# State-space block, then gated rotary attention block, with a final RMS norm

A Trainium2 kernel in Tile, and a series of changes to it. Each change is traced through the code, then its result is given.

The kernel walks a list of `units`, most of them a pair of 128-row slices of a weight block; `ORDER` begins with block B0 (units 0 to 7) and the `dt` block (unit 8). For most units SP loads raw weights, ACT and DVE split them into a high and a low float32r part, and PE accumulates three products per slice into a PSUM bank of tag `mm`. Many finished banks are scaled on ACT, turned by DVE and DMA copies, and handed to Python generators in `side`, which interleave convolution, state-space, norm and attention work with the matmuls. Tiles in pool `big` share named single slots `y0` to `y7` and `op`, and smaller tiles come from hand-kept slot lists. The kernel enters `tc.manual_schedule()`, while the framework supplies the waits for each tracked read and write.

## The inputs

The reference program's inputs, by name, type and shape:

~~~text
x: float32 [1, 256, 2048]
a_norm_g: float32 [1, 2048]
a_w_in: float32 [1, 2048, 10304]
a_conv_w: float32 [1, 4, 6144]
a_conv_b: float32 [1, 6144]
a_dt_bias: float32 [1, 64]
a_A_log: float32 [1, 64]
a_D: float32 [1, 64]
a_gnorm_g: float32 [1, 4096]
a_w_out: float32 [1, 4096, 2048]
kv_norm_g: float32 [2048]
w_kv: float32 [2048, 4096]
b_norm_g: float32 [1, 2048]
b_w_in: float32 [1, 2048, 4096]
b_w_out: float32 [1, 2048, 2048]
final_norm_g: float32 [2048]
~~~

## The kernel

This version passes the check below. Parts that the changes do not touch are left out, as marked.

~~~python
import math
from contextlib import ExitStack
import concourse.bass as bass
import concourse.tile as tile
from concourse import mybir
from concourse._compat import with_exitstack
from concourse.masks import make_identity
F32 = mybir.dt.float32
F32R = mybir.dt.float32r
I32 = mybir.dt.int32
AF = mybir.ActivationFunctionType
OP = mybir.AluOpType
P = 128
L = 256
D = 2048
DI = 4096
CONV = 6144
NIN = 10304
G = 8
NH = 16
NEG = -1.0e30
EPS = 1e-5
RAW_BUFS = 4
HI_BUFS = 5
LOOK = 3
MAIN_BANKS = 4
LAG = 1500.0
MARGIN = 750.0
MARGIN_PE = 3000.0
ORDER = "B0 d0 C0 x0 z0 x1 z1 z3 x2 B1 z2 x3 o0 o1 C1 x4 o2 z4 x5 z5 o3 x6 z6 o10 x7 o11 o12 o21 z7 o23 o13 o22 o20 p0 p1 p2 p3".split()
LOAD = 4700.0
WRITE = 5000.0
READ = 7000.0
CALM = 7000.0
STREAM = "z7"
LULL = 1500.0
CROSS = 180.0
class Slots:
    def __init__(self, pool, sizes, banks=None):
        self.pool, self.banks, self.held = pool, banks, {}
        self.shape = {t: shape for t, (shape, _) in sizes.items()}
        self.idle = {t: list(range(n)) for t, (_, n) in sizes.items()}
    def free(self, tag):
        return len(self.idle[tag])
    def make(self, tag, i):
        return self.pool.tile(self.shape[tag], F32, name=tag, tag=f"{tag}{i}", bufs=1)
    def take(self, tag):
        assert self.idle[tag], tag
        i = self.idle[tag].pop(0)
        t = self.make(tag, i)
        self.held[t.tensor.name, t.offset] = tag, i
        if self.banks is not None:
            self.banks.add(t.tensor.name)
        return t
    def give(self, key):
        tag, i = self.held.pop(key)
        self.idle[tag].append(i)
class Parts(Slots):
    def __init__(self, pool, tag, place, shape, n):
        super().__init__(pool, {tag: (shape, n)})
        self.place, self.n, self.tile = place, n, None
    def make(self, tag, i):
        if self.tile is None:
            rows, *cols = self.shape[tag]
            self.tile = self.pool.tile([rows, self.n, *cols], F32, name=tag, tag=self.place)
        return self.tile[:, i]
class Clock:
    def __init__(self):
        self.writes, self.reads, self.last, self.banks = {}, {}, 0.0, set()
    def part(self, a):
        if a.tensor.name in self.banks:
            return a.tensor.name, 0, 0
        row = a.ap[0][0]
        first = a.offset % row if row else a.offset
        return a.tensor.name, first, first + sum(step * (n - 1) for step, n in a.ap[1:])
    def after(self, log, part, engine):
        name, lo, hi = part
        return max([end + (engine.latency if by is engine else CROSS) for x, y, end, by in log.get(name, ())
                    if x <= hi and y >= lo], default=0.0)
    def put(self, log, part, end, engine):
        name, lo, hi = part
        log[name] = [e for e in log.get(name, ()) if e[0] < lo or e[1] > hi][-7:] + [(lo, hi, end, engine)]
class Paced:
    def __init__(self, clock, engine, cost, latency):
        self.clock, self.engine, self.cost, self.latency, self.ns = clock, engine, cost, latency, 0.0
    def __getattr__(self, name):
        call = getattr(self.engine, name)
        def run(out, *args, **kw):
            c = self.clock
            ins = [c.part(a) for a in (*args, *kw.values()) if isinstance(a, bass.AP)]
            to = c.part(out)
            start = max([self.ns, c.after(c.writes, to, self), c.after(c.reads, to, self)]
                        + [c.after(c.writes, i, self) for i in ins])
            self.ns = c.last = start + self.cost(name, out, args, kw)
            c.put(c.writes, to, self.ns, self)
            for i in ins:
                c.put(c.reads, i, self.ns, self)
            return call(out, *args, **kw)
        return run
class Side:
    def __init__(self, clock, engines):
        self.gens, self.clock, self.engines = [], clock, engines
    def add(self, gen, ready=None):
        self.gens.append([gen, ready, self.clock.last])
# ... lines 105 to 118 left out
    def some(self, most):
        PE = self.engines[0]
        for entry in list(self.gens):
            if most <= 0 or any(e.ns > PE.ns + LAG for e in self.engines):
                return
            if entry[2] <= PE.ns - (MARGIN_PE if getattr(entry[1], "pe", False) else MARGIN):
                most -= self.advance(entry)
    def step(self):
        return sum([self.advance(entry) for entry in list(self.gens)])
@with_exitstack
def trunk_kernel(ctx: ExitStack, tc: tile.TileContext, x, xT, params, heads, a_w_in, a_w_dt, a_w_out, w_kv, b_w_in,
# ... lines 130 to 132 left out
    def is_ap(v):
        return isinstance(v, bass.AP)
    def pe_cost(name, out, args, kw):
        n = math.prod(out.shape[1:])
        if name == "transpose":
            return n / 1.2
        if kw["rhs"].dtype == F32R:
            return n / 2.4 + 13.5
        return 4 * n / 2.4 * (0.56 if out.shape[0] == 64 else 1.02)
    def act_cost(name, out, args, kw):
        fixed = 50.0 if args[0].tensor.name in clock.banks else 93.0
        return math.prod(out.shape[1:]) / 1.2 + fixed + 94.0 * sum(
            is_ap(kw.get(k)) for k in ("scale", "bias", "accum_out"))
    def dve_cost(name, out, args, kw):
        n = max(math.prod(a.shape[1:]) for a in (out, *filter(is_ap, args)))
        scalars = {"tensor_scalar": args[1:3], "scalar_tensor_tensor": args[1:2]}.get(name, ())
        return n / 0.96 + 69.0 + 60.0 * sum(map(is_ap, scalars))
    PE = Paced(clock, nc.tensor, pe_cost, 0.0)
    ACT = Paced(clock, nc.scalar, act_cost, 143.0)
    DVE = Paced(clock, nc.vector, dve_cost, 127.0)
    POOL, SP = nc.gpsimd, nc.sync
    def dram(t, offset, ap):
        return bass.AP(tensor=t.tensor, offset=t.offset + offset, ap=ap)
    const = ctx.enter_context(tc.tile_pool(name="const", bufs=1))
    big = ctx.enter_context(tc.tile_pool(name="big", bufs=1))
    wts = ctx.enter_context(tc.tile_pool(name="wts", bufs=RAW_BUFS))
    hbm = ctx.enter_context(tc.tile_pool(name="hbm", bufs=1, space=bass.MemoryType.DRAM))
    psum = ctx.enter_context(tc.tile_pool(name="psum", bufs=1, space=bass.MemoryType.PSUM))
    scratch = ExitStack()
    work = scratch.enter_context(tc.tile_pool(name="ssd", bufs=2, reuse_waits="tile"))
    S = [Slots(work, {"T": ([P, 512], 2), "u": ([P, 4, L], 1), "xs": ([P, 4, L], 4), "xd": ([P, 2, 512], 1),
# ... lines 164 to 166 left out
    B = {}
    ctx.enter_context(tc.manual_schedule())
    side = Side(clock, [PE, ACT, DVE])
    def of(tag):
        return next(s for s in (banks, S[0], spare) if tag in s.shape)
    def can(*tags):
        def ready():
            return all(of(t).free(t) >= tags.count(t) for t in tags)
        ready.pe = "s" in tags
        return ready
    def take(tag):
        return of(tag).take(tag)
    freed = []
    def give(*tiles):
        for t in tiles:
            key = t.tensor.name, t.offset
            freed.append((next(s for s in (banks, S[0], spare) if key in s.held), key, clock.last))
    def settle(until):
        for f in [f for f in freed if f[2] <= until]:
            f[0].give(f[1])
            freed.remove(f)
    def force(until):
        settle(math.inf)
        hurry[0] = True
        while not until():
            assert side.step(), "side work waits for itself"
            settle(math.inf)
        hurry[0] = False
    def some(most):
        settle(PE.ns - MARGIN)
        side.some(most)
    def copied(t, begin=0.0, issue=700.0):
        copies[0] = max(PE.ns, copies[0], begin) + issue
        clock.put(clock.writes, clock.part(t), copies[0] + READ, POOL)
        return copies[0] + READ
    hurry = [False]
    quiet = [0.0]
    def lull(more=0.0):
        return hurry[0] or PE.ns >= quiet[0] + more
    def begun_now(begin=0.0):
        quiet[0] = max(PE.ns, quiet[0], begin) + LULL
    def make_room(tag):
        force(can(tag))
    blocks = []
    def block(w, n, ks, operand, form, evac, key):
        blocks.append(dict(w=w, n=n, ks=ks, operand=operand, form=form, evac=evac, key=key))
    units = []
    def lay_out():
        for b in blocks:
            ks = b["ks"][::16 if b["form"] == "dt" else 2]
            if b["form"] == "rows":
                units.extend([(b, k, None) for k in ks[:3]] + [(b, k, j) for j in (0, 1) for k in ks[3:]])
            else:
                units.extend((b, k, None) for k in ks)
        def late(first, n, m):
            i = next(i for i, u in enumerate(units) if u[0] is first)
            p, q = units[i:i + n], units[i + n:i + 2 * n]
            units[i:i + 2 * n] = p[:n - m] + q[:n - m] + p[n - m:] + q[n - m:]
        late(blocks[n_out], 4, 2)
        late(blocks[n_fin], 8, 2)
    RAW, HI, LO = {}, {}, {}
    loads, copies, ended = [0.0], [0.0], {}
    def load(u, half=None):
        if u >= len(units) or units[u][2] == 1:
            return
        b, k, _ = units[u]
        if b["form"] == "dt":
            t = wts.tile([P, 16, 64], F32, name="raw_dt", tag="raw")
            SP.dma_start(t.rearrange("p k c -> p (k c)"), b["w"])
        else:
            t = RAW[0] if half else wts.tile([P, 2, 512], F32, name="raw", tag="raw")
            if half is None:
                SP.dma_start(t.rearrange("p i c -> p (i c)"), b["w"][b["n"], k // 2])
            else:
                SP.dma_start(t[:, half, :], b["w"][b["n"], 0][:, half * 512:(half + 1) * 512])
        RAW[u] = t
        loads[0] = max(loads[0] + 1200.0, DVE.ns)
        clock.put(clock.writes, clock.part(t), loads[0] + LOAD, SP)
    def split(u):
        b, k, j = units[u]
        if j == 1:
            HI[u], LO[u] = HI.pop(("kept", k)), LO.pop(("kept", k))
            return lambda: None
        t = RAW.pop(u)
        if b["form"] == "dt":
            HI[u] = big.tile([P, 16, P], F32R, name="dtp", tag="y6")
            hi, lo = HI[u][:, :, :64], HI[u][:, :, 64:]
        else:
            hi = wts.tile([P, 2, 512], F32R, name="hi", tag="hi", bufs=HI_BUFS)
            lo = wts.tile([P, 2, 512], F32R, name="lo", tag="lo", bufs=HI_BUFS)
            HI[u], LO[u] = hi, lo
        if j == 0:
            HI["kept", k], LO["kept", k] = hi, lo
        ACT.ns = max(ACT.ns, ended.get(u - HI_BUFS, 0.0))
        if not u:
            def part(i):
                ACT.activation(hi[:, i, :], t[:, i, :], AF.Copy)
                DVE.tensor_sub(lo[:, i, :], t[:, i, :], hi[:, i, :].bitcast(F32))
            return part
        ACT.activation(hi, t, AF.Copy)
        return lambda: DVE.tensor_sub(lo, t, hi.bitcast(F32))
    accs, held = {}, []
    def bank(name):
        t = psum.tile([P, 512], F32, name=name, tag="mm", bufs=MAIN_BANKS)
        clock.banks.add(t.tensor.name)
        return t
    def products(u):
        b, k, row = units[u]
        acc = accs.setdefault(id(b), {})
        if b["form"] == "dt":
            ps, w = bank("ps_dt"), HI.pop(u)
            for i in range(16):
                if i == 6:
                    first_norm()
                    for acc, j in held:
                        blocks[0]["evac"](acc, j)
                PE.matmul(ps, lhsT=w[:, i, :], rhs=b["operand"](i), start=i == 0, stop=i == 15)
            b["evac"](ps)
            some(4)
            return
        hi, lo, k0, k1 = HI.pop(u), LO.pop(u), b["ks"][0], b["ks"][-1]
        last = k + 1 == k1
        rows = (0, 1) if row is None else (row,)
        for j in rows:
            if k == k0:
                acc[j] = bank("ps")
            for i in range(2):
                xo = b["operand"](k + i)
                first, end = k + i == k0, k + i == k1
                xh, xl = xo[:, j * P:(j + 1) * P], xo[:, L + j * P:L + (j + 1) * P]
                PE.matmul(acc[j], lhsT=xh, rhs=hi[:, i, :], start=first, stop=False)
                PE.matmul(acc[j], lhsT=xl, rhs=hi[:, i, :], start=False, stop=False)
                PE.matmul(acc[j], lhsT=xh, rhs=lo[:, i, :], start=False, stop=end)
                if not end:
                    some(2)
            if last and u == 7:
                held.append((acc[j], j))
            elif last:
                b["evac"](acc[j], j)
            if u < 8:
                next(prep, None)
            some(2)
    turned = [0]
    def turn(ps, t, rows=None):
        if rows is not None:
            ACT.activation(ps, ps, AF.Copy, scale=rows[:, t:t + 1])
        if t == 0:
            make_room("U")
            st["U"] = take("U")
            turned[0] += 1
            st["D"] = hbm.tile([L, 512], F32, name="turned", tag=f"D{turned[0] % 2}")
        make_room("T")
        T, U, D = take("T"), st["U"], st["D"]
        DVE.transpose(T.rearrange("p (q j l) -> p q j l", q=4, j=4), ps.rearrange("p (j q l) -> p q j l", q=4, j=4))
        SP.dma_start(D[t * P:(t + 1) * P, :], T)
        written = DVE.ns + WRITE
        freed.append((S[0], (T.tensor.name, T.offset), written))
        if t:
            for q in range(4):
                src = bass.AP(tensor=D.tensor, offset=D.offset + q * P, ap=[[512, 32], [32 * 512, 8], [1, P]])
                POOL.dma_start(U[32 * q:32 * q + 32].rearrange("p (b c) -> p b c", b=8), src)
            begun_now(written)
            return U, copied(U, written, 4 * 600.0)
        return U, None
    def by_channel(U):
        return U.rearrange("p (b j l) -> p j b l", b=8, j=4)
    def in_32s(a):
        return a.rearrange("p j (b l) -> p j b l", l=32)
    g_a = const.tile([P, 16], F32, name="g_a")
    nc.scalar.dma_start(g_a, params[:, :16])
    xt = [big.tile([P, 8, L], F32, name=f"xt{t}", tag=f"y{4 + t}") for t in range(2)]
    xv = x[0].rearrange("(t p) d -> p t d", p=P)
    def load_x(k, n):
        SP.dma_start(xt[k // 8][:, k % 8:k % 8 + n, :], xT[:, k:k + n, :])
    load_x(0, 1)
    ident = const.tile([P, P], F32, name="ident")
    make_identity(nc, ident)
    par = const.tile([P, 336], F32, name="par")
    dta = const.tile([64, 2], F32, name="dta")
    tri = const.tile([P, 384], F32, name="tri", tag="c0")
    POOL.memset(tri, 1.0)
    for c in (0, 256):
        POOL.affine_select(out=tri[:, c:c + P], in_=tri[:, c:c + P], compare_op=OP.is_ge, fill=0.0, base=0,
                           pattern=[[1, P]], channel_multiplier=-1)
    def rsqrt(t, count):
        v, h, y, a = (t[:, i, :] for i in range(4))
        DVE.tensor_scalar(v, v, 1.0 / count, EPS, op0=OP.mult, op1=OP.add)
        if DVE.ns > PE.ns:
            yield
        DVE.tensor_scalar(y.bitcast(I32), v.bitcast(I32), 1, None, op0=OP.logical_shift_right)
        DVE.tensor_scalar(h, v, -0.5, None, op0=OP.mult)
        if DVE.ns > PE.ns:
            yield
        DVE.tensor_scalar(y.bitcast(I32), y.bitcast(I32), -1, 0x5F3759DF, op0=OP.mult, op1=OP.add)
        if DVE.ns > PE.ns:
            yield
        for _ in range(3):
            DVE.tensor_mul(a, y, y)
            if DVE.ns > PE.ns:
                yield
            DVE.tensor_mul(a, a, h)
            if DVE.ns > PE.ns:
                yield
            DVE.scalar_tensor_tensor(y, a, 1.5, y, op0=OP.add, op1=OP.mult)
            if DVE.ns > PE.ns:
                yield
    def root(t, count):
        v, h, y, a = (t[:, i, :] for i in range(4))
        DVE.tensor_scalar(v, v, 1.0 / count, EPS, op0=OP.mult, op1=OP.add)
        ACT.activation(h, v, AF.Sqrt)
        DVE.reciprocal(y, h)
        DVE.tensor_mul(a, y, y)
        DVE.tensor_mul(a, a, v)
        DVE.tensor_scalar(a, a, -0.5, 1.5, op0=OP.mult, op1=OP.add)
        DVE.tensor_mul(y, y, a)
    ones = const.tile([P, 2], F32, name="ones")
    DVE.memset(ones[:, 0:1], 1.0)
    ACT.activation(ones[:, 1:2], ones[:, 0:1], AF.Sqrt)
    ss = const.tile([P, 2, 4], F32, name="ss")
    early = big.tile([P, 2, 1024], F32, name="early", tag="y0")
    DVE.memset(early[:, 0, 512:512 + P], 1.0)
    warm = take("s")
    def warm_up():
        w = early[:, 0, 512:512 + P]
        PE.matmul(warm.rearrange("p (a c) -> p a c", a=4), lhsT=w, rhs=w[:, None, :].to_broadcast([P, 4, P]),
                  start=True, stop=True)
    warm_up()
    warm_up()
    nt = const.tile([P, 4, 2], F32, name="r0")
    r0 = nt[:, 2, :]
    r0h = const.tile([P, 2], F32, name="r0h")
    def squares(h):
        total, s = early[:, 0, :512], early[:, 1, h % 2 * 512:(h % 2 + 1) * 512]
        v = xt[h // 4][:, h % 4 * 2:h % 4 * 2 + 2, :].rearrange("p k l -> p (k l)")
        ACT.activation(s if h else total, v, AF.Square)
        if h:
            DVE.tensor_add(total, total, s)
    def first_norm():
        p = take("s")
        for t in range(2):
            for i in range(2):
                PE.matmul(p[:, t:t + 1], lhsT=early[:, 0, i * L + t * P:i * L + (t + 1) * P], rhs=ones[:, 0:1],
                          start=i == 0, stop=i == 1)
        DVE.tensor_copy(nt[:, 0, :], p[:, 0:2])
        give(p)
        root(nt, D)
        DVE.tensor_scalar(r0h, r0, 0.5, None, op0=OP.mult)
    cbias, cw = par[:, 0:48], par[:, 112:304]
    g_gn, g_kv, g_b, Dv = par[:, 48:80], par[:, 80:96], par[:, 96:112], par[:, 304:336]
    negA = const.tile([64, 1], F32, name="negA")
    def parameters():
        ACT.activation(negA, dta[:, 1:2], AF.Exp)
        DVE.tensor_scalar(negA, negA, -1.0, None, op0=OP.mult)
    def operand(dst, v, gain):
        ACT.activation(dst[:, :L], v, AF.Copy, scale=gain)
        DVE.scalar_tensor_tensor(dst[:, L:], v, gain, dst[:, :L].bitcast(F32), op0=OP.mult, op1=OP.subtract)
    def operands(dst, v, n=L):
        ACT.activation(dst[:, :, :n], v, AF.Copy)
        DVE.tensor_sub(dst[:, :, n:], v, dst[:, :, :n].bitcast(F32))
    hT = big.tile([P, 16, 2 * L], F32R, name="hT", tag="op")
    yn = {}
    st = {}
    when = {}
    def h_gen():
        for k in range(16):
            operand(hT[:, k, :], xt[k // 8][:, k % 8, :], g_a[:, k:k + 1])
            st["h", k] = True
            yield
    def dt_evac(ps):
        w = big.tile([P, 5, L], F32, name="dtw", tag="y7")
        v, t, t2 = (w[0:64, i, :] for i in range(3))
        ACT.activation(t, ps[0:64, L:], AF.Copy)
        DVE.tensor_copy(t2, ps[64:128, :L])
        DVE.tensor_add(v, ps[0:64, :L], t)
# ... lines 441 to 443 left out
        for i in range(2):
            PE.transpose(p[:, i * P:(i + 1) * P], r0[:, i:i + 1].to_broadcast([P, P]), ident)
        DVE.tensor_mul(v, v, p[0:64])
        give(p)
        DVE.tensor_scalar(v, v, dta[:, 0:1], None, op0=OP.add)
        side.add(dt_gen(w))
    def dt_gen(w):
        u, m, e, s, s2 = (w[0:64, i, :] for i in range(5))
        DVE.scalar_tensor_tensor(m, u, -1.0, u, op0=OP.mult, op1=OP.min)
        yield
        ACT.activation(e, m, AF.Exp)
# ... lines 455 to 471 left out
        DVE.tensor_scalar(b, dt, negA, None, op0=OP.mult)
        POOL.memset(u, 1.0)
        yield
        DVE.tensor_tensor_scan(a, u, b, 0.0, OP.mult, OP.add)
        yield
        AC = hbm.tile([64, L], F32, name="AC")
        POOL.dma_start(AC, a)
        st["AC"] = AC
        b = w[:, 2, :]
        DVE.tensor_copy(b[64:128, :], a)
        DVE.tensor_copy(b[0:64, :], dt)
        yield DVE.ns + 3000.0
        yield can("s")
        p = take("s")[:, :L].rearrange("p (t c) -> p t c", t=2)
        for t in range(2):
            PE.transpose(p[:, t, :], b[:, t * P:(t + 1) * P], ident)
        yield
        dal = const.tile([P, 2, P], F32, name="dal", tag="c1")
        ACT.activation(dal, p, AF.Copy)
        give(p)
        st["dal"] = dal
    def conv_gen(U, there, c, key, group=None):
        yield there
        yield can("u", "xs")
        u, v = take("u"), take("xs")
        ACT.activation(in_32s(u), by_channel(U), AF.Copy)
        give(U)
        yield
        for j in range(4):
            k = 3 * 48 + c + j
            ACT.activation(v[:, j, :], u[:, j, :], AF.Identity, bias=cbias[:, c + j:c + j + 1], scale=cw[:, k:k + 1])
        for i in (1, 2, 3):
            yield
            for j in range(4):
                k = (3 - i) * 48 + c + j
                DVE.scalar_tensor_tensor(v[:, j, i:], u[:, j, :L - i], cw[:, k:k + 1], v[:, j, i:],
                                         op0=OP.mult, op1=OP.add)
        yield
# ... lines 510 to 517 left out
        U = u.rearrange("p j l -> p (j l)")
# ... lines 519 to 521 left out
        X = hbm.tile([P, 1024], F32, name="turned_x", tag=f"X{group % 2}")
# ... lines 523 to 537 left out
    def conv_evac(c, key, group=None):
        def evac(ps, t):
            U, there = turn(ps, t, r0)
            if t:
                side.add(conv_gen(U, there, c, key, group))
        return evac
    def cb_gen(q):
        B, C = st.pop(("B", q)), st.pop(("C", q))
        yield max(when["B", q], when["C", q])
        for j in range(4):
            yield can("s", "cb")
            p, cb = take("s")[:, :384], take("cb")
            PE.matmul(p[:, 0:256], lhsT=B[:, j, 0:P], rhs=C[:, j, :], start=True, stop=True)
# ... lines 551 to 556 left out
    def c_evac(q):
        base = conv_evac(40 + 4 * q, ("C", q))
        def evac(ps, t):
            base(ps, t)
            if t:
                side.add(cb_gen(q), lambda: ("B", q) in st and ("C", q) in st)
        return evac
    def em_gen(g, j):
        c = 4 * g + j
        E = take("em")
        AC = st["AC"]
        R = bass.AP(tensor=AC.tensor, offset=AC.offset + 2 * c * L, ap=[[0, P], [L, 2], [1, L]])
        POOL.dma_start(E[:, :, :L], R)
        begun_now()
        yield copied(E)
# ... lines 572 to 578 left out
        yield lambda: ("cb", g) in st
        DVE.tensor_mul(E, E, st["cb", g][:, None, :].to_broadcast([P, 2, 384]))
        st["em", g, j], when["em", g, j] = E, clock.last
        st["ems", g] = st.get(("ems", g), 0) + 1
        if st["ems", g] == 4:
            give(st["cb", g])
    def y_gen(g):
        yield lambda: ("xd", g) in st and st.get(("ems", g)) == 4
        yield max(when["xd", g], *(when["em", g, j] for j in range(4)))
        yield can("s", "s")
        xd, y = st["xd", g], st["xs", g]
        Q = []
        for i in (0, 2):
            q = take("s").rearrange("p (j l) -> p j l", j=2)
            Q.append(q)
            for j in (i, i + 1):
                E = st.pop(("em", g, j))
# ... lines 596 to 610 left out
        yield lambda: ("z", g) in st
        z = st["z", g]
        for i in (0, 2):
            v = y[:, i:i + 2, :].rearrange("p j (b l) -> p j b l", l=32)
            DVE.tensor_mul(v, v, by_channel(z)[:, i:i + 2])
            yield
        st["y", g] = y
        st["n", g] = 4
        if g not in (1, 3):
            give(z)
    def norm_gen(g):
        y = st.pop(("y", g))
        if g == 4:
            yield lambda: st.get(("n", 3)) == 4
        if g > 4:
            yield lambda: ("done", "o13" if g == 7 else "o3") in st
        s = big.tile([P, 4, L], F32, name="squares", tag=f"y{g % 5}")
        ACT.activation(s, y, AF.Square)
        yield
        DVE.tensor_add(s[:, 0:2, :], s[:, 0:2, :], s[:, 2:4, :])
        DVE.tensor_add(s[:, 0, :], s[:, 0, :], s[:, 1, :])
        yield can("s")
        p = take("s")[:, :L].rearrange("p (t c) -> p t c", t=2)
        for t in range(2):
            PE.transpose(p[:, t, :], s[:, 0, t * P:(t + 1) * P], ident)
        yield
        v = const.tile([P, 4, 2], F32, name=f"nt{g % 2}")
        DVE.tensor_reduce(v[:, 0, :], p, axis=mybir.AxisListType.X, op=OP.add)
        give(p)
        yield
        yield from rsqrt(v, 512)
        r = v[:, 2, :]
        yield can("s")
        R = take("s")[:, :L]
        for t in range(2):
            PE.transpose(R[:, t * P:(t + 1) * P], r[:, t:t + 1].to_broadcast([P, P]), ident)
        yield
        for j in range(4):
            DVE.scalar_tensor_tensor(y[:, j, :], y[:, j, :], g_gn[:, 4 * g + j:4 * g + j + 1], R,
                                     op0=OP.mult, op1=OP.mult)
        give(R)
        yn[g] = big.tile([P, 4, 2 * L], F32R, name=f"yn{g}", tag=f"y{g % 5}")
        yield
        operands(yn[g], y)
        give(y)
        for j in range(4):
            st["yn", 4 * g + j] = True
    def z_gen(U, there, g):
        yield there
        if g in (1, 3):
            yield lambda: g == 1 or st.get(("n", 1)) == 4
            z = big.tile([P, 1024], F32, name=f"z{g}", tag="y4")
        else:
            yield can("z")
            z = take("z")
        ACT.activation(z, U, AF.Tanh)
        yield
        DVE.scalar_tensor_tensor(z, z, 1.0, U, op0=OP.add, op1=OP.mult)
        give(U)
        st["z", g] = z
    def z_evac(g):
        def evac(ps, t):
            U, there = turn(ps, t, r0h)
            if t:
                side.add(z_gen(U, there, g))
        return evac
    def x_evac(g):
        base = conv_evac(4 * g, ("xs", g), g)
        def evac(ps, t):
            base(ps, t)
            if not t:
                return
            for j in range(4):
                side.add(em_gen(g, j), lambda: "AC" in st and can("em")() and lull())
            side.add(y_gen(g))
            side.add(norm_gen(g), lambda: st.get(("n", g)) == 4)
        return evac
    def h_op(k):
        return hT[:, k, :]
    def open_b():
        force(lambda: not side.gens)
        scratch.close()
        p = scratch.enter_context(tc.tile_pool(name="att", bufs=2, reuse_waits="tile"))
# ... lines 694 to 696 left out
        B["x1T"] = [p.tile([P, 8, L], F32, name=f"x1T{i}", tag=f"V{i}", bufs=1) for i in range(2)]
        cs = p.tile([P, 2, L], F32, name="cs", bufs=1)
        POOL.dma_start(cs, rope_cs)
        B["cs"] = cs
        negm = const.tile([P, L], F32, name="negm", tag="c1")
        POOL.memset(negm, 0.0)
        POOL.affine_select(out=negm[:, P:], in_=negm[:, P:], compare_op=OP.is_ge, fill=NEG, base=0,
                           pattern=[[-1, P]], channel_multiplier=1)
        B["negm"] = negm
    def x1_load(t):
        for n in range(4):
            yield lambda: lull(LULL) and ("o", n) in st and can("T")()
            x1, w, c = B["x1"][t], take("T"), slice(n * 512, (n + 1) * 512)
            POOL.dma_start(w, xv[:, t, c])
            begun_now()
            yield copied(w)
            DVE.tensor_add(x1[:, c], x1[:, c], w)
            give(w)
            st["x1", t] = n
    def x1_gen(n):
        p, x1 = B["p"], B["x1"]
        for k in range(4 * n, 4 * n + 4):
            yield can("s")
            q = take("s")[:, :L]
            for t in range(2):
                PE.transpose(q[:, t * P:(t + 1) * P], x1[t][:, k * P:(k + 1) * P], ident)
            if k < 4 * n + 2:
                t = k - 4 * n
                yield can("T")
                s = take("T")
                ACT.activation(s, x1[t][:, n * 512:(n + 1) * 512], AF.Square, accum_out=ss[:, t, n:n + 1])
                give(s)
                st["squares", n, t] = True
            yield
            w = B["x1T"][k // 8][:, k % 8, :]
            ACT.activation(w, q, AF.Copy)
            give(q)
            operand(B["kvop"][:, k, :], w, g_kv[:, k:k + 1])
            st["kv", k] = True
    def out_evac(n, first, last):
        def evac(ps, t):
            if "x1" not in B:
                B["x1"] = [big.tile([P, D], F32, name=f"x1{i}", tag=f"y{7 - i}") for i in range(2)]
            v = B["x1"][t][:, n * 512:(n + 1) * 512]
            if first:
                ACT.activation(v, ps, AF.Copy)
                if t:
                    st["o", n] = True
# ... lines 745 to 750 left out
            if n == 0:
                B["kvop"] = big.tile([P, 16, 2 * L], F32R, name="kvop", tag="op")
            side.add(x1_gen(n))
            if n == 3:
                side.add(r1_gen())
                B["K"] = [big.tile([P, 8, L], F32, name=f"K{i}", tag=f"y{4 + i}") for i in range(2)]
        return evac
    def r1_gen():
        yield lambda: all(("squares", n, t) in st for n in range(4) for t in range(2))
        p = B["p"]
        r1 = p.tile([P, 4, 2], F32, name="r1", bufs=1)
# ... lines 762 to 765 left out
        r1h = p.tile([P, 2], F32, name="r1h", bufs=1)
# ... lines 767 to 769 left out
        R = take("s")[:, :L]
# ... lines 771 to 773 left out
        rB = const.tile([P, L], F32, name="rB", tag="c0")
# ... lines 775 to 777 left out
        csr = p.tile([P, 2, L], F32, name="csr", bufs=1)
        DVE.tensor_mul(csr, B["cs"], rB[:, None, :].to_broadcast([P, 2, L]))
        B["csr"] = csr
        bop = [big.tile([P, 4, 2 * L], F32R, name=f"bop{i}", tag=f"y{i}") for i in range(4)]
# ... lines 782 to 790 left out
        B["V"] = [p.tile([P, 2, 1024], F32, name=f"V{i}", tag=f"V{i}", bufs=1) for i in range(2)]
# ... lines 792 to 809 left out
    def rope(dst, u, cs):
        tmp = take("T")
        t, dst = in_32s(tmp.rearrange("p (h l) -> p h l", h=2)), in_32s(dst)
        cos, sin = (in_32s(cs[:, i:i + 1, :]).to_broadcast([P, 2, 8, 32]) for i in range(2))
        DVE.tensor_mul(t[0:64], u[64:128], sin[64:128])
        DVE.tensor_mul(t[64:128], u[0:64], sin[0:64])
        DVE.tensor_mul(dst, u, cos)
        DVE.tensor_add(dst, dst, t)
        give(tmp)
    class Half:
        def __init__(self, U, i, left):
            self.U, self.heads, self.left = U, by_channel(U)[:, 2 * i:2 * i + 2], left
        def read(self):
            self.left[0] -= 1
            if not self.left[0]:
                give(self.U)
    def two(U):
        left = [2]
        return [Half(U, i, left) for i in range(2)]
    def k_evac(n):
        def gen(half, there, h):
            yield there
            yield can("T")
            rope(B["K"][h // 8][:, h % 8:h % 8 + 2, :], half.heads, B["csr"])
            half.read()
            st["k", h] = True
        def evac(ps, t):
            U, there = turn(ps, t)
            if t:
                for i, half in enumerate(two(U)):
                    side.add(gen(half, there, 4 * n + 2 * i), lambda: "csr" in B)
        return evac
    def v_evac(n):
        def evac(ps, t):
            if "V" not in B:
                force(lambda: "V" in B)
            ACT.activation(B["V"][n // 2][:, t, n % 2 * 512:(n % 2 + 1) * 512], ps, AF.Copy,
                           scale=B["r1h"][:, t:t + 1])
            if n == 3 and t:
                B["oop"] = big.tile([P, 16, 2 * L], F32R, name="oop", tag="op")
        return evac
    scale = float(P) ** -0.5
    def att_gen(half, there, h0):
# ... lines 853 to 889 left out
        W = take("PT")
        DVE.transpose(W.rearrange("p e l -> p (e l)").rearrange("p (b k l) -> p k b l", b=4, k=6),
                      E.rearrange("p e (k b l) -> p (e k) b l", k=3, b=4))
        X = hbm.tile([P, 768], F32, name="turned_E", tag=f"E{h0 // 2 % 2}")
# ... lines 894 to 925 left out
    def q_evac(n):
        def evac(ps, t):
            U, there = turn(ps, t)
            if t:
                for i, half in enumerate(two(U)):
                    side.add(att_gen(half, there, 4 * n + 2 * i))
        return evac
    def gate_gen(U, there, n):
        yield there
        for c in (slice(0, 512), slice(512, 1024)):
            yield can("T")
            th = take("T")
            ACT.activation(th, U[:, c], AF.Tanh, scale=0.5)
            yield
            DVE.scalar_tensor_tensor(U[:, c], th, 1.0, U[:, c], op0=OP.add, op1=OP.mult)
            give(th)
        for i, half in enumerate(two(U)):
            st["gate", 4 * n + 2 * i] = half
    def zb_evac(n):
        def evac(ps, t):
            U, there = turn(ps, t)
            if t:
                side.add(gate_gen(U, there, n))
        return evac
    def b_op(k):
        return B["bop"][k // 4][:, k % 4, :]
# ... lines 952 to 955 left out
    for kind, n in ("z0", "q0", "q1", "q2", "z1", "q3", "z2", "z3"):
        n = int(n)
        if kind == "q":
            block(b_w_in, n, range(16), b_op, "x", q_evac(n), "b")
        else:
            block(b_w_in, 4 + n, range(16), b_op, "x", zb_evac(n), "b")
    def fin_add(n, t, ps):
        v = B["x1"][t][:, n * 512:(n + 1) * 512]
        DVE.tensor_add(v, ps, v)
        make_room("T")
        s = take("T")
        ACT.activation(s, v, AF.Square, accum_out=ss[:, t, n:n + 1])
        give(s)
        return v
    def fin_evac(n):
        def evac(ps, t):
            if n == 1 and t == 0:
                ACT.activation(ones[:, 1:2], ones[:, 0:1], AF.Sqrt)
            if n == 0 and t == 0:
                B["gf"] = big.tile([P, D], F32, name="gf", tag="y0")
                POOL.dma_start(B["gf"], dram(final_norm_g, 0, [[0, P], [1, D]]))
            v = fin_add(n, t, ps)
            DVE.tensor_mul(v, v, B["gf"][:, n * 512:(n + 1) * 512])
        return evac
    def fin_part():
        p = B["p"].tile([P, 2], F32, name="part", bufs=1)
        DVE.tensor_reduce(p, ss[:, :, 0:3], axis=mybir.AxisListType.X, op=OP.add)
        DVE.tensor_scalar(p, p, 1.0 / D, EPS, op0=OP.mult, op1=OP.add)
        B["part"] = p
    def last_evac(ps, t):
# ... lines 986 to 992 left out
        sq, w = take("T"), B["p"].tile([P, 7], F32, name="sfin", bufs=2)
# ... lines 994 to 1004 left out
        for engine, c, e in ((DVE, 0, 256), (ACT, 256, 1024), (DVE, 1024, 1536), (None, 1536, 2048)):
            if engine is ACT:
                ACT.activation(o[:, c:e], o[:, c:e], AF.Copy, scale=y)
            elif engine is DVE:
                DVE.tensor_scalar(o[:, c:e], o[:, c:e], y, None, op0=OP.mult)
            else:
                DVE.scalar_tensor_tensor(o[:, c:e], o[:, c:e], y, gf[:, c:e], op0=OP.mult, op1=OP.mult)
            SP.dma_start(dram(out, t * P * D + c, [[D, P], [1, e - c]]), o[:, c:e])
    n_fin = len(blocks)
    for n in range(4):
        block(b_w_out, n, range(16), lambda k: B["oop"][:, k, :], "rows" if n == 3 else "x",
              last_evac if n == 3 else fin_evac(n), "op")
    names = {id(blocks[i]): name for i, name in names.items()}
    lay_out()
    first_p = next(i for i, u in enumerate(units) if u[0] is blocks[n_out])
    prep = h_gen()
    load(0, 0)
    load_x(1, 1)
    load(0, 1)
    for h in range(1, 4):
        load_x(2 * h, 2)
        load(h)
    part = split(0)
    for i in range(2):
        next(prep)
        part(i)
    banks.give((warm.tensor.name, warm.offset))
    load_x(8, 2)
    load(4)
    begun = 1
    for u in range(len(units)):
        while begun <= min(u + (1 if u < 8 else 2 if u < 9 else LOOK), len(units) - 1):
            split(begun)()
            load(begun + RAW_BUFS)
            if begun < 4:
                load_x(8 + 2 * begun, 2)
            if begun == 3:
                SP.dma_start(par, params[:, 16:])
                SP.dma_start(dta, heads)
            begun += 1
        if 1 <= u <= 7:
            squares(u - 1)
        if u == 7:
            squares(7)
            parameters()
        if u == 9:
            DVE.tensor_scalar(par[:, 0:48], par[:, 0:48], 0.5, None, op0=OP.mult)
            DVE.tensor_scalar(cw, cw, 0.5, None, op0=OP.mult)
        b, k, _ = units[u]
        need = b["key"], k + (15 if b["form"] == "dt" else 1)
        if need not in st:
            force(lambda: need in st)
        if u == first_p + 4:
            open_b()
        products(u)
        ended[u] = PE.ns
        if k + 2 > b["ks"][-1]:
            st["done", names.get(id(b))] = True
    scratch.close()
_OUTS = [((1, 256, 2048), 'float32')]
def _rope_table():
    import numpy as _np
    f = _np.float32
    inv = f(10000.0) ** (-_np.arange(0, 128, 2, dtype=f) / f(128))
    ang = _np.arange(256, dtype=f)[:, None] * inv[None, :]
    cos, sin = _np.cos(ang).T, _np.sin(ang).T
    return _np.ascontiguousarray(_np.stack([_np.concatenate([cos, cos]), _np.concatenate([sin, -sin])], axis=1),
                                 dtype=f)
def _laid_out(inputs):
    import numpy as _np
    def tiles(w):
        k, n = w.shape
        return w.reshape(k // 256, 2, 128, n // 512, 512).transpose(3, 0, 2, 1, 4).reshape(n // 512, k // 256, 128, 1024)
    def channels(v):
        return v.reshape(-1, 128).T
# ... lines 1080 to 1082 left out
    dt = w[:, first:].reshape(16, 128, 64).transpose(1, 0, 2).reshape(128, 1024)
    conv = _np.concatenate([channels(i["a_conv_w"][0][t]) for t in range(4)], axis=1)
    d = _np.repeat(i["a_D"][0].reshape(32, 2), 64, axis=1).T
    params = _np.concatenate([channels(i["a_norm_g"]), channels(i["a_conv_b"]), channels(i["a_gnorm_g"]),
                              channels(i["kv_norm_g"]), channels(i["b_norm_g"]), conv, d], axis=1)
    heads = _np.stack([i["a_dt_bias"][0], i["a_A_log"][0]], axis=1)
    xt = i["x"][0].T.reshape(16, 128, 256).transpose(1, 0, 2)
    return [("x", i["x"]), ("xT", xt), ("params", params), ("heads", heads), ("a_w_in", tiles(w[:, :first])), ("a_w_dt", dt),
            ("a_w_out", tiles(i["a_w_out"][0])), ("w_kv", tiles(i["w_kv"])), ("b_w_in", tiles(i["b_w_in"][0])),
            ("b_w_out", tiles(i["b_w_out"][0])), ("final_norm_g", i["final_norm_g"]), ("rope_cs", _rope_table())]
def kernel(**inputs):
    import numpy as _np
    import concourse.bacc as _bacc
    import concourse.tile as _tile
    from concourse import mybir as _mybir
    from concourse.bass_utils import run_bass_kernel_spmd as _run
    nc = _bacc.Bacc("TRN2", target_bir_lowering=False, num_devices=1)
    arrays, args = {}, []
    named = [(n, _np.ascontiguousarray(a)) for n, a in _laid_out(inputs)]
    for name, a in named:
        arrays[f"in_{name}_dram"] = a
        args.append(nc.dram_tensor(f"in_{name}_dram", a.shape, _mybir.dt.from_np(a.dtype), kind="ExternalInput").ap())
    for i, (shape, dtype) in enumerate(_OUTS):
        dt = _mybir.dt.from_np(_np.dtype(dtype))
        args.append(nc.dram_tensor(f"out_{i}_dram", shape, dt, kind="ExternalOutput").ap())
    with _tile.TileContext(nc) as tc:
        trunk_kernel(tc, *args)
    r = _run(nc, [arrays], core_ids=[0])
    got = tuple(r.results[0][f"out_{i}_dram"] for i in range(len(_OUTS)))
    return got[0]
~~~

## The check

Each version is built for the chip and then run in the instruction-level simulator with its race detector on. The run must end, and the outputs must be finite and agree with the reference within bounds. A version can fail by a data race (a PSUM bank conflict among them), a semaphore race, a deadlock, NaN or inf, wrong values, a read of memory that it has not written, or a refusal by the build. The simulator fills memory that was never written with NaN and refuses most reads of bytes that still belong to an earlier tile. Tile gives a tile its slot at its first write; tiles of one tag take their slots in the order in which the code first writes them, while other ready work may be reordered; a deadlock over slots is found when the kernel is built.

## Change 1, to the kernel above

~~~diff
--- before.py
+++ after.py
@@ -276,10 +276,6 @@
         if b["form"] == "dt":
             ps, w = bank("ps_dt"), HI.pop(u)
             for i in range(16):
-                if i == 6:
-                    first_norm()
-                    for acc, j in held:
-                        blocks[0]["evac"](acc, j)
                 PE.matmul(ps, lhsT=w[:, i, :], rhs=b["operand"](i), start=i == 0, stop=i == 15)
             b["evac"](ps)
             some(4)
@@ -383,7 +379,7 @@
     DVE.memset(ones[:, 0:1], 1.0)
     ACT.activation(ones[:, 1:2], ones[:, 0:1], AF.Sqrt)
     ss = const.tile([P, 2, 4], F32, name="ss")
-    early = big.tile([P, 2, 1024], F32, name="early", tag="y0")
+    early = big.tile([P, 2, 1024], F32, name="early", tag="y6")
     DVE.memset(early[:, 0, 512:512 + P], 1.0)
     warm = take("s")
     def warm_up():
@@ -415,6 +411,8 @@
     g_gn, g_kv, g_b, Dv = par[:, 48:80], par[:, 80:96], par[:, 96:112], par[:, 304:336]
     negA = const.tile([64, 1], F32, name="negA")
     def parameters():
+        DVE.tensor_scalar(cw, cw, 0.5, None, op0=OP.mult)
+        DVE.tensor_scalar(cbias, cbias, 0.5, None, op0=OP.mult)
         ACT.activation(negA, dta[:, 1:2], AF.Exp)
         DVE.tensor_scalar(negA, negA, -1.0, None, op0=OP.mult)
     def operand(dst, v, gain):
@@ -1031,25 +1029,24 @@
     banks.give((warm.tensor.name, warm.offset))
     load_x(8, 2)
     load(4)
+    POOL.dma_start(par, params[:, 16:])
+    POOL.dma_start(dta, heads)
     begun = 1
     for u in range(len(units)):
-        while begun <= min(u + (1 if u < 8 else 2 if u < 9 else LOOK), len(units) - 1):
+        while begun <= min(u + (1 if u < 7 else u - 5 if u < 7 + LOOK else LOOK), len(units) - 1):
             split(begun)()
             load(begun + RAW_BUFS)
             if begun < 4:
                 load_x(8 + 2 * begun, 2)
-            if begun == 3:
-                SP.dma_start(par, params[:, 16:])
-                SP.dma_start(dta, heads)
             begun += 1
-        if 1 <= u <= 7:
+        if 1 <= u <= 8:
             squares(u - 1)
+        if u == 8:
+            first_norm()
+            for ps, j in held:
+                blocks[0]["evac"](ps, j)
         if u == 7:
-            squares(7)
             parameters()
-        if u == 9:
-            DVE.tensor_scalar(par[:, 0:48], par[:, 0:48], 0.5, None, op0=OP.mult)
-            DVE.tensor_scalar(cw, cw, 0.5, None, op0=OP.mult)
         b, k, _ = units[u]
         need = b["key"], k + (15 if b["form"] == "dt" else 1)
         if need not in st:
~~~

The change runs `first_norm` and the `held` evacuations ahead of the `dt` products, issues the `par` and `dta` loads from `POOL`, halves `cw` and `cbias` in `parameters`, widens the split window, and puts `early` under tag `y6`. Two things are to be checked: whether every access to `early` precedes the first write of `dtp` in `y6`, and whether `par` is loaded before `parameters` halves it.

`early` is made with `tag="y6"` in `big`, whose `bufs=1`, and `split` makes `dtp` under the same tag. `early` takes the slot at its `DVE.memset`. Units 0 to 7 are B0, so the `dt` unit is 8. At `u` = 7 `begun` is 8 and the bound is 7 + (7 - 5) = 9. So `split(8)` writes `dtp` by `ACT.activation(hi, t, AF.Copy)` ahead of `squares(6)` in the same trip, and ahead of `squares(7)` and `first_norm()` at `u` = 8.

Under `tc.manual_schedule()` ACT's stream follows the code, and the Trainium skill's page "TensorE: Matmul & The Clock Gate" calls ACT strict FIFO. The `dtp` write waits for the slot of `early`; that slot is freed after `squares(6)`, `squares(7)` and `first_norm()`; both squares queue on ACT behind that write. `load(12)` stops too: four `raw` slots hold units 8 to 11, and unit 8 is read by the stuck activation.

`POOL.dma_start(par, params[:, 16:])` precedes the loop, and `parameters()` at `u == 7` reads `par` through tracked views, so that place holds. The circle over `y6` remains.

Verdict: it deadlocks.

Result: the version deadlocked.

~~~text
DeadlockException: Deadlock detected!
Tile dtp_301 (needed by I-302, InstActivation from kernel.py::98) is waiting for a slot of tag 'y6' of pool 'big' (bufs=1); all of that tag's slots are held by early_94.
Tile raw_304 (needed by I-305, InstDMACopy from kernel.py::239) is waiting for a slot of tag 'raw' (without tag= or offset=, a tile's tag is its name) of pool 'wts' (bufs=4); all of that tag's slots are held by raw_233, raw_257, raw_281, raw_dt_209.
If the tiles on a line above must be live at the same time, raise bufs= for their tag or give some of them another tag.
  line 1105, in kernel: with _tile.TileContext(nc) as tc:
~~~

## Change 2, to the kernel above

~~~diff
--- before.py
+++ after.py
@@ -276,10 +276,6 @@
         if b["form"] == "dt":
             ps, w = bank("ps_dt"), HI.pop(u)
             for i in range(16):
-                if i == 6:
-                    first_norm()
-                    for acc, j in held:
-                        blocks[0]["evac"](acc, j)
                 PE.matmul(ps, lhsT=w[:, i, :], rhs=b["operand"](i), start=i == 0, stop=i == 15)
             b["evac"](ps)
             some(4)
@@ -415,6 +411,8 @@
     g_gn, g_kv, g_b, Dv = par[:, 48:80], par[:, 80:96], par[:, 96:112], par[:, 304:336]
     negA = const.tile([64, 1], F32, name="negA")
     def parameters():
+        DVE.tensor_scalar(cw, cw, 0.5, None, op0=OP.mult)
+        DVE.tensor_scalar(cbias, cbias, 0.5, None, op0=OP.mult)
         ACT.activation(negA, dta[:, 1:2], AF.Exp)
         DVE.tensor_scalar(negA, negA, -1.0, None, op0=OP.mult)
     def operand(dst, v, gain):
@@ -1031,25 +1029,24 @@
     banks.give((warm.tensor.name, warm.offset))
     load_x(8, 2)
     load(4)
+    POOL.dma_start(par, params[:, 16:])
+    POOL.dma_start(dta, heads)
     begun = 1
     for u in range(len(units)):
-        while begun <= min(u + (1 if u < 8 else 2 if u < 9 else LOOK), len(units) - 1):
+        while begun <= min(u + (1 if u < 7 else u - 5 if u < 7 + LOOK else LOOK), len(units) - 1):
             split(begun)()
             load(begun + RAW_BUFS)
             if begun < 4:
                 load_x(8 + 2 * begun, 2)
-            if begun == 3:
-                SP.dma_start(par, params[:, 16:])
-                SP.dma_start(dta, heads)
             begun += 1
-        if 1 <= u <= 7:
+        if 1 <= u <= 8:
             squares(u - 1)
+        if u == 8:
+            first_norm()
+            for ps, j in held:
+                blocks[0]["evac"](ps, j)
         if u == 7:
-            squares(7)
             parameters()
-        if u == 9:
-            DVE.tensor_scalar(par[:, 0:48], par[:, 0:48], 0.5, None, op0=OP.mult)
-            DVE.tensor_scalar(cw, cw, 0.5, None, op0=OP.mult)
         b, k, _ = units[u]
         need = b["key"], k + (15 if b["form"] == "dt" else 1)
         if need not in st:
~~~

The change runs `first_norm` and the `held` evacuations before the `dt` products, loads `par` and `dta` from `POOL`, halves `cw` and `cbias` in `parameters`, and splits further ahead from unit 7. Two things are to be checked: whether each `hi` and `lo` slot the wider window reuses belongs to a unit whose products are already issued, and whether `squares(7)` and `first_norm` precede every use of `r0`.

`HI_BUFS` is 5, and unit 8 takes no `hi` or `lo` slot, because its operand is `dtp`. The bound is 9 at `u` = 7, 11 at 8, 13 at 9 and 13 again at 10. Among `hi` tiles, units 9, 10, 11, 12 and 13 follow units 3, 4, 5, 6 and 7 into their slots. The tightest case is unit 13, split at `u` = 9: it takes the slot of unit 7, whose `products` were issued in trip 7. Units 9 to 13 are then live, five in five slots, so for its slot each new write waits only on matmuls already ahead of it.

`squares(h)` covers two of the sixteen slices of `xt`, and trips 1 to 8 call it for 0 to 7. At `u` = 8 `squares(7)` stands before `first_norm()`, which reads the full total and leaves `r0` in `nt[:, 2, :]`. The `held` evacuations come next and `dt_evac` follows inside `products(8)`, so both read a written `r0`.

`par` is loaded before the loop, and its views `cw` and `cbias` are halved once, at `u == 7`, before the first `conv_gen` is added at `u == 8`.

Verdict: it passes the check.

Result: the version passed the check.

## Change 3, to the kernel above

~~~diff
--- before.py
+++ after.py
@@ -629,26 +629,25 @@
         yield
         DVE.tensor_add(s[:, 0:2, :], s[:, 0:2, :], s[:, 2:4, :])
         DVE.tensor_add(s[:, 0, :], s[:, 0, :], s[:, 1, :])
-        yield can("s")
-        p = take("s")[:, :L].rearrange("p (t c) -> p t c", t=2)
-        for t in range(2):
-            PE.transpose(p[:, t, :], s[:, 0, t * P:(t + 1) * P], ident)
-        yield
-        v = const.tile([P, 4, 2], F32, name=f"nt{g % 2}")
-        DVE.tensor_reduce(v[:, 0, :], p, axis=mybir.AxisListType.X, op=OP.add)
-        give(p)
-        yield
+        yield
+        DVE.transpose(s[:, 1, :], s[:, 0, :])
+        DVE.tensor_reduce(s[:, 2, 0:8], s[:, 1, :].rearrange("p (b c) -> p b c", b=8), axis=mybir.AxisListType.X, op=OP.add)
+        yield
+        for q in range(1, 4):
+            ACT.activation(s[0:32, 2, 8 * q:8 * q + 8], s[32 * q:32 * q + 32, 2, 0:8], AF.Copy)
+        yield
+        v = s[0:32, 3, 0:32].rearrange("p (i b) -> p i b", i=4)
+        DVE.tensor_reduce(v[:, 0, :], s[0:32, 2, 0:32].rearrange("p (q b) -> p b q", q=4), axis=mybir.AxisListType.X, op=OP.add)
         yield from rsqrt(v, 512)
-        r = v[:, 2, :]
-        yield can("s")
-        R = take("s")[:, :L]
-        for t in range(2):
-            PE.transpose(R[:, t * P:(t + 1) * P], r[:, t:t + 1].to_broadcast([P, P]), ident)
+        R = s[:, 0, :]
+        DVE.transpose(R[0:32], v[:, 2, :][:, :, None].to_broadcast([32, 8, 32]))
+        yield
+        for q in range(1, 4):
+            ACT.activation(R[32 * q:32 * q + 32], R[0:32], AF.Copy)
         yield
         for j in range(4):
             DVE.scalar_tensor_tensor(y[:, j, :], y[:, j, :], g_gn[:, 4 * g + j:4 * g + j + 1], R,
                                      op0=OP.mult, op1=OP.mult)
-        give(R)
         yn[g] = big.tile([P, 4, 2 * L], F32R, name=f"yn{g}", tag=f"y{g % 5}")
         yield
         operands(yn[g], y)
~~~

The change replaces the PE transposes and PSUM tiles in `norm_gen` with 32×32 `DVE.transpose` calls and `ACT` copies between quadrants, all inside `s`. Two things are to be checked: whether the block transposes, broadcast input and copies put each position's factor in its own column of `R` on all 128 partitions, and whether the last read of `R` precedes the first write of `yn[g]` under the shared tag.

After the two adds, `s[:, 0, :]` holds sums over the four `j` slices. The block transpose puts input row 32q+p, column 32b+c at row 32q+c, column 32b+p of `s[:, 1, :]`. Reducing each block of 32 leaves, at row 32q+c and column b of `s[:, 2, 0:8]`, quadrant q's sum for position 32b+c. Three ACT copies bring quadrants 1 to 3 to rows 0 to 31, columns 8q+b, and the strided reduce adds four partials into `v[:, 0, :]`: 128 rows times 4 slices, the 512 passed to `rsqrt`.

The result sits at row c, column b of `v[:, 2, :]`. Broadcast over 32 columns and transposed, row x, column 32b+c of `R[0:32]` holds position 32b+c's factor for every x. Three copies fill rows 32 to 127, so all 128 rows are written.

`R` is `s[:, 0, :]`, last read by four `DVE.scalar_tensor_tensor` calls. They precede `operands(yn[g], y)`, which writes `yn[g]` first, in the same generator. The `y{g % 5}` slot therefore passes on after those reads.

Verdict: it passes the check.

Result: the version passed the check.

## Change 4, on top of change 2

~~~diff
--- before.py
+++ after.py
@@ -276,6 +276,10 @@
         if b["form"] == "dt":
             ps, w = bank("ps_dt"), HI.pop(u)
             for i in range(16):
+                if i == 6:
+                    first_norm()
+                    for acc, j in held:
+                        blocks[0]["evac"](acc, j)
                 PE.matmul(ps, lhsT=w[:, i, :], rhs=b["operand"](i), start=i == 0, stop=i == 15)
             b["evac"](ps)
             some(4)
~~~

The change puts a `first_norm` call and a loop over `held` back at step 6 of the `dt` products, while the same call and loop at `u == 8` stay. Two things are to be checked: whether each accumulator in `held` is scaled by `r0` and evacuated exactly once, and whether each `("B", 0)` entry in `st` comes from one `conv_gen` with its slots returned.

`products(7)` appends two entries to `held`, one per `j`, and neither loop over `held` removes any. At `u == 8` the main loop runs `first_norm()` and evacuates both; `products(8)` follows and at `i == 6` does the same again. The evacuation calls `turn(ps, t, r0)`, which begins with `ACT.activation(ps, ps, AF.Copy, scale=rows[:, t:t + 1])`, in place in the bank. The second `first_norm()` derives the same `r0` from unchanged `early`, so the second pass carries the accumulator times `r0` squared.

Each evacuation with `t` = 1 adds a `conv_gen` for key `("B", 0)`, so there are two. They stand in order in `side.gens`, `copied` gives the second a later `there`, and the single `u` slot admits one at a time. C0's `conv_gen` is added eight units later, behind both. The second entry thus replaces the first in `st` before `cb_gen(0)`, which also needs `("C", 0)`, pops once; the replaced entry is never popped.

`cb_gen(0)` then multiplies `C` by a `B` built from doubly scaled data, for four of the eight groups. The output values are wrong.

Verdict: it gives wrong values.

Result: the version gave wrong values.

~~~text
output 0 (1, 256, 2048): relative error 3.973e-02 (under 2e-2 is asked for); farthest at (0, 28, 1561): 96.46124267578125 for -25.556625366210938
~~~

## Change 5, on top of change 2

~~~diff
--- before.py
+++ after.py
@@ -276,6 +276,10 @@
         if b["form"] == "dt":
             ps, w = bank("ps_dt"), HI.pop(u)
             for i in range(16):
+                if i == 6:
+                    first_norm()
+                    for acc, j in held:
+                        blocks[0]["evac"](acc, j)
                 PE.matmul(ps, lhsT=w[:, i, :], rhs=b["operand"](i), start=i == 0, stop=i == 15)
             b["evac"](ps)
             some(4)
@@ -411,8 +415,6 @@
     g_gn, g_kv, g_b, Dv = par[:, 48:80], par[:, 80:96], par[:, 96:112], par[:, 304:336]
     negA = const.tile([64, 1], F32, name="negA")
     def parameters():
-        DVE.tensor_scalar(cw, cw, 0.5, None, op0=OP.mult)
-        DVE.tensor_scalar(cbias, cbias, 0.5, None, op0=OP.mult)
         ACT.activation(negA, dta[:, 1:2], AF.Exp)
         DVE.tensor_scalar(negA, negA, -1.0, None, op0=OP.mult)
     def operand(dst, v, gain):
~~~

The change restores `first_norm` and the `held` loop inside the `dt` products, keeps those at `u == 8`, and removes the two halvings from `parameters`. Two things are to be checked: whether each accumulator in `held` is scaled by `r0` and evacuated exactly once, and whether `cw` and `cbias` are halved somewhere before `conv_gen` reads them.

`held` keeps its two entries through both loops. The loop at `u == 8` scales each bank in place by `r0` through `turn`, and the loop at `i == 6` of `products(8)` scales the same banks again. Block B0 is therefore evacuated twice, the second time with `r0` squared. This is a fault, confined to B0.

In the version it starts from, `cw` and `cbias` are multiplied by 0.5 in `parameters`, and its loop has no halving at `u == 9`. The diff deletes both lines. `_laid_out` builds `params` from `a_conv_w` and `a_conv_b` with no factor, so `conv_gen` now reads full weights in its `AF.Identity` activation and its three taps. The gate's form is printed in `z_gen`: tanh of `U`, then `(z + 1) * U`, on a `U` scaled by `r0h`, half of `r0`. The convolution got that half through `cw` and `cbias`.

Every convolution sum of x, B and C now reaches its activation doubled. Neither fault stops the run, and both meet in the final comparison. The missing halves touch all convolution blocks and dominate, so the output values are wrong.

Verdict: it gives wrong values.

Result: the version gave wrong values.

~~~text
output 0 (1, 256, 2048): relative error 3.463e-01 (under 2e-2 is asked for); farthest at (0, 250, 1136): 184.85227966308594 for -362.2672119140625
~~~

## Change 6, on top of change 2

~~~diff
--- before.py
+++ after.py
@@ -379,7 +379,7 @@
     DVE.memset(ones[:, 0:1], 1.0)
     ACT.activation(ones[:, 1:2], ones[:, 0:1], AF.Sqrt)
     ss = const.tile([P, 2, 4], F32, name="ss")
-    early = big.tile([P, 2, 1024], F32, name="early", tag="y0")
+    early = big.tile([P, 2, 1024], F32, name="early", tag="y6")
     DVE.memset(early[:, 0, 512:512 + P], 1.0)
     warm = take("s")
     def warm_up():
@@ -1029,11 +1029,9 @@
     banks.give((warm.tensor.name, warm.offset))
     load_x(8, 2)
     load(4)
-    POOL.dma_start(par, params[:, 16:])
-    POOL.dma_start(dta, heads)
     begun = 1
     for u in range(len(units)):
-        while begun <= min(u + (1 if u < 7 else u - 5 if u < 7 + LOOK else LOOK), len(units) - 1):
+        while begun <= min(u + (1 if u < 8 else 2 if u < 9 else LOOK), len(units) - 1):
             split(begun)()
             load(begun + RAW_BUFS)
             if begun < 4:
~~~

The change moves `early` to tag `y6`, removes the `POOL` loads of `par` and `dta`, and restores the narrower split window. Two things are to be checked: whether `par` and `dta` are still written by some load before `parameters` reads them, and whether every access to `early` comes before the split of the `dt` unit first writes `dtp` in `y6`.

In the version it starts from, the two `POOL.dma_start` lines ahead of the loop fill `par` and `dta`; the loop's `SP` loads are already gone there. The diff deletes the `POOL` lines, so `parameters()` at `u == 7` reads `dta` and `cw` with nothing loaded. That is a fault of its own. It is not met first: in trip 7 `parameters()` stands after the splits, and a deadlock over slots is found at build time, before any byte is read.

`early` now owns the one slot of `y6`, and `dtp` needs it. With the narrow window the bound at `u` = 7 is 8, so `split(8)` issues the `ACT.activation` into `dtp` there. `squares(6)` follows in that trip; `squares(7)` and `first_norm()` follow at `u` = 8, and all three access `early`.

Under `tc.manual_schedule()` both squares sit on ACT behind the `dtp` write. That write waits for the release of `early`, and the release waits for those squares. `load(12)` also waits: units 8 to 11 fill four `raw` slots, and unit 8 needs the blocked activation. The circle is closed.

Verdict: it deadlocks.

Result: the version deadlocked.

~~~text
DeadlockException: Deadlock detected!
Tile dtp_299 (needed by I-300, InstActivation from kernel.py::98) is waiting for a slot of tag 'y6' of pool 'big' (bufs=1); all of that tag's slots are held by early_94.
Tile raw_302 (needed by I-303, InstDMACopy from kernel.py::239) is waiting for a slot of tag 'raw' (without tag= or offset=, a tile's tag is its name) of pool 'wts' (bufs=4); all of that tag's slots are held by raw_231, raw_255, raw_279, raw_dt_207.
If the tiles on a line above must be live at the same time, raise bufs= for their tag or give some of them another tag.
  line 1103, in kernel: with _tile.TileContext(nc) as tc:
~~~
